# A change to a kernel

A Trainium2 kernel in Tile. Each change is traced through the code before it is run; then its result is given, and at the end why.

## The inputs

From the reference program:

~~~python
D_MODEL = 1024
BATCH = 1
SEQ = 512
DEPTH = 1
N_META = 16
BLOCK_Q = 128
DIFF_HEADS = 8
DIFF_HEAD_DIM = 64
DIFF_V_DIM = 2 * DIFF_HEAD_DIM
DIFF_QK = DIFF_HEADS * 2 * DIFF_HEAD_DIM
DIFF_WIDTH = DIFF_HEADS * DIFF_V_DIM
SB_HEADS = 16
SB_HEAD_DIM = 64
SB_WIDTH = SB_HEADS * SB_HEAD_DIM
IN_SIZES = [DIFF_QK, DIFF_QK, DIFF_WIDTH, DIFF_WIDTH,
            SB_WIDTH, SB_WIDTH, SB_WIDTH, SB_WIDTH,
            D_MODEL, D_MODEL]
IN_OFFSETS = [int(v) for v in np.cumsum(IN_SIZES)[:-1]]
N_IN = int(sum(IN_SIZES))
DN_ALPHA = (2.0 * DEPTH) ** 0.25
DN_BETA = (8.0 * DEPTH) ** -0.25
LN_EPS = 1e-5
RMS_EPS = 1e-5
kernel_name = 'hybrid_diffattn_stickbreaking_gated_merge'
_drawn_inputs = setup_inputs
def setup_inputs(seed: int = 0) -> dict:
    key = jax.random.key(seed)
    ks = jax.random.split(key, 14)
    f32 = jnp.float32
    x = jax.random.normal(ks[0], (BATCH, SEQ, D_MODEL), f32)
    meta_tokens = jax.random.normal(ks[1], (N_META, D_MODEL), f32)
    emb_ln_g = 1.0 + 0.02 * jax.random.normal(ks[2], (D_MODEL,), f32)
    emb_ln_b = 0.02 * jax.random.normal(ks[3], (D_MODEL,), f32)
    col_scale = np.concatenate([np.full((n,), DN_BETA if i in (2, 6) else 1.0, np.float32)
                                for i, n in enumerate(IN_SIZES)])
    w_in = jax.random.normal(ks[4], (DEPTH, D_MODEL, N_IN), f32) * (D_MODEL ** -0.5) * jnp.asarray(col_scale)
    b_gate = 0.01 * jax.random.normal(ks[5], (DEPTH, 2, D_MODEL), f32)
    diff_lambda = 0.1 * jax.random.normal(ks[6], (DEPTH, 4, DIFF_HEAD_DIM), f32)
    diff_subln_g = 1.0 + 0.02 * jax.random.normal(ks[7], (DEPTH, DIFF_V_DIM), f32)
    w_br_diff = jax.random.normal(ks[8], (DEPTH, DIFF_WIDTH, D_MODEL), f32) * (DIFF_WIDTH ** -0.5) * DN_BETA
    w_br_sb = jax.random.normal(ks[9], (DEPTH, SB_WIDTH, D_MODEL), f32) * (SB_WIDTH ** -0.5) * DN_BETA
    w_out = jax.random.normal(ks[10], (DEPTH, D_MODEL, D_MODEL), f32) * (D_MODEL ** -0.5) * DN_BETA
    ln_g = 1.0 + 0.02 * jax.random.normal(ks[11], (DEPTH, D_MODEL), f32)
    ln_b = 0.02 * jax.random.normal(ks[12], (DEPTH, D_MODEL), f32)
    return {'x': x, 'meta_tokens': meta_tokens, 'emb_ln_g': emb_ln_g, 'emb_ln_b': emb_ln_b,
            'w_in': w_in, 'b_gate': b_gate, 'diff_lambda': diff_lambda, 'diff_subln_g': diff_subln_g,
            'w_br_diff': w_br_diff, 'w_br_sb': w_br_sb, 'w_out': w_out, 'ln_g': ln_g, 'ln_b': ln_b}
def setup_inputs(seed=0):
    import zlib
    import numpy as np
    out = dict(_drawn_inputs(seed))
    spreads = {}
    factors = {'meta_tokens': 4.293,
     'emb_ln_g': 2.765,
     'emb_ln_b': 2.734,
     'b_gate': 34.679,
     'diff_lambda': 5.519,
     'diff_subln_g': 34.807,
     'ln_g': 7.984,
     'ln_b': 8.168}
    for name, (base, spread) in spreads.items():
        noise = np.random.default_rng([zlib.crc32(name.encode()), seed]).standard_normal(out[name].shape)
        drawn = base * np.exp(spread * noise) if base else spread * noise
        out[name] = __import__('jax').numpy.asarray(drawn.astype(out[name].dtype))
    for name, factor in factors.items():
        out[name] = (out[name] * factor).astype(out[name].dtype)
    return out
~~~

## The kernel

This version passes the check below. Parts that the changes do not touch are left out, as marked.

~~~python
from contextlib import ExitStack
import concourse.bass as bass
import concourse.tile as tile
from concourse import mybir
from concourse.bass import ds, ts
from concourse.masks import make_identity
from concourse._compat import with_exitstack
F32 = mybir.dt.float32
F32R = mybir.dt.float32r
BF16 = mybir.dt.bfloat16
AF = mybir.ActivationFunctionType
ALU = mybir.AluOpType
PSUM = bass.MemoryType.PSUM
P = 128
D = 1024
KT = D // P
S = 512
M = 16
L = M + S
NB = S // P
H2 = L // 2
EPS = 1e-5
LAM_INIT = 0.8 - 0.6
DN_ALPHA = 2.0 ** 0.25
NKEY = [M + P * (i + 1) for i in range(NB)]
AOFF = [0, 256, 640, 1152]
AW = 1792
ZOFF = [0, 144, 416, 816]
ZW = 1344
COL = dict(qd=0, kd=1024, vd=2048, gd=3072, qs=4096, ks=5120, vs=6144, gs=7168, md=8192, ms=9216)
ORDERED = [mybir.EngineType.PE, mybir.EngineType.DVE, mybir.EngineType.Activation, mybir.EngineType.Pool]
WARM = 14
TD = (0.85, 11.0, 14.5)
QOFF = [0, 96, 224, 352, 480]
LO, HI = slice(0, 64), slice(64, 128)
@with_exitstack
def hybrid_block_kernel(ctx: ExitStack, tc: tile.TileContext, x, meta, emb_g, emb_b, w_in, b_gate,
                        diff_lambda, subln_g, w_br_d, w_br_s, w_out, ln_g, ln_b, out):
    nc = tc.nc
    v, s, g, pe = nc.vector, nc.scalar, nc.gpsimd, nc.tensor
# ... lines 41 to 44 left out
    const = ctx.enter_context(tc.tile_pool(name="const", bufs=1))
    hpool = ctx.enter_context(tc.tile_pool(name="hT", bufs=1))
    wpool = ctx.enter_context(tc.tile_pool(name="w", bufs=3))
    ypool = ctx.enter_context(tc.tile_pool(name="y", bufs=1))
    gpool = ctx.enter_context(tc.tile_pool(name="g", bufs=6))
    early = ExitStack()
    apool = early.enter_context(tc.tile_pool(name="a", bufs=3))
    pj = ctx.enter_context(tc.tile_pool(name="pj", bufs=3, space=PSUM))
    psc = ctx.enter_context(tc.tile_pool(name="psc", bufs=2, space=PSUM))
    ptp = ctx.enter_context(tc.tile_pool(name="ptp", bufs=2, space=PSUM))
    pav = ctx.enter_context(tc.tile_pool(name="pav", bufs=1, space=PSUM))
    UNITS = [("d", h) for h in range(8)] + [("s", p) for p in range(8)]
    seq = [("qd", 0), ("qd", 1), ("kd", 0), ("vd", 0)]
    for u, (kind, n) in enumerate(UNITS):
        if u + 1 < len(UNITS):
            seq += [(x + UNITS[u + 1][0], UNITS[u + 1][1]) for x in "kv"]
            if u + 2 < len(UNITS):
                seq.append(("q" + UNITS[u + 2][0], UNITS[u + 2][1]))
            if kind == "s":
                seq += [("gd", n), ("gs", n)]
    seq += [("gd", 7), ("md", 0), ("md", 1), ("md", 2), ("gs", 7)]
    seq += [("md", j) for j in range(3, 8)] + [("BD", p) for p in range(4)] + [("ms", j) for j in range(4)]
    seq += [x for p in range(4) for x in ([("BS", p), ("ms", 4 + p)] if p < 2 else [("ms", 6), ("ms", 7), ("BS", 2)]
                                          if p == 2 else [("BS", 3)])]
    items, names, loads = [], [], []
    for n, (kind, i) in enumerate(seq):
        if kind in ("BD", "BS"):
            w = w_br_d if kind == "BD" else w_br_s
            (a11, a12), (a21, a22) = [[w[:, ts(k, 4), ts(2 * i + m, P)] for k in range(2)] for m in range(2)]
            o = len(loads)
            loads += [(a11, None), (a21, a11), (a21, a22), (a12, None), (a22, None)]
            items += [o, o + 1, (o + 2, o), o + 3, o + 2, o + 4, (None, o + 3)]
        elif n < 4:
            items += [None, None]
        else:
            c = COL[kind] + i * P
            items += [len(loads), len(loads) + 1]
            loads += [(w_in[:, ts(k, 4), c:c + P], None) for k in range(2)]
        names += [(kind, i)] * (len(items) - len(names))
    for c in range(2):
        loads += [(w_out[:, k, ts(c, 512)], None) for k in range(KT)]
    WOUT = len(loads) - 2 * KT
    left = [0] * len(loads)
    for item in items:
        for l in item if isinstance(item, tuple) else [item]:
            if l is not None:
                left[l] += 1
    for l in range(WOUT, len(loads)):
        left[l] = 1
    raw0 = ypool.tile([P, 4, KT, P], F32, tag="ys", name="raw0")
    raws, split, adds = {}, [], []
    rings = {False: ("raw", 6, []), True: ("rawa", 4, [])}
    state = {"l": 0, "h": 0, "sum": None, "n": 0}
    pools = {False: wpool}
    def first_load(n):
        kind, i = seq[n]
        nc.sync.dma_start(raw0[:, n], w_in[:, :, ds(COL[kind] + i * P, P)])
    def fetch(most=99):
        while state["l"] < len(loads) and most:
            l = state["l"]
            src, more = loads[l]
            tag, bufs, log = rings[more is not None]
            if len(log) >= bufs and left[log[-bufs]] or (more is not None) not in pools:
                return
            raw = pools[more is not None].tile([P, 4, P], F32, tag=tag, name=tag, bufs=bufs)
            nc.sync.dma_start(raw if l < WOUT else raw.rearrange("p a b -> p (a b)"), src)
            if more is not None:
                adds.append((state["n"], l, more))
            raws[l] = raw
            log.append(l)
            state["l"] += 1
            most -= 1
    def add_up(now):
        while adds and (now is None or adds[0][0] <= now):
            _, l, more = adds.pop(0)
            g.dma_start(raws[l], more, accum_op=ALU.add)
    def hi(h):
        assert len(split) == h
        item = items[h]
        for l in item if isinstance(item, tuple) else [item]:
            assert l not in [l for _, l, _ in adds], "not added up yet"
        if item is None:
            raw = raw0[:, h // 2, ts(h % 2, 4)]
        elif isinstance(item, tuple):
            first, second = item
            one = state["sum"] if first is None else raws[first]
            raw = one if first is None else pools[True].tile([P, 4, P], F32, tag="sum", name="sum", bufs=2)
            v.tensor_tensor(raw, one, raws[second], op=ALU.add)
            for l in item:
                if l is not None:
                    left[l] -= 1
            state["sum"] = raw
        else:
            raw = raws[item]
        wh, wl = [wpool.tile([P, 4, P], F32R, tag=w, name=w, bufs=6) for w in ("wh", "wl")]
        split.append((raw, wh, wl))
        s.copy(wh, raw)
    def lo(h, eng=v):
        raw, wh, wl = split[h]
        eng.tensor_tensor(wl, raw, wh.bitcast(F32), op=ALU.subtract)
        if isinstance(items[h], int):
            left[items[h]] -= 1
    AHEAD = 4
    def prep(h):
        state["n"] += 1
        add_up(state["n"] - 1)
        if h < len(items):
            hi(h)
            lo(h)
        fetch()
    def take(kind, i, count=2):
        h = state["h"]
        assert names[h:h + count] == [(kind, i)] * count, (names[h:h + count], kind, i)
        state["h"] += count
        return h
    def follow(ins, other):
        tc.add_manual_dep(ins, other.name, mybir.DependencyInfo(mybir.DependencyClass.NoSync, mybir.DependencyReason.DATA),
                          reason="order")
    def keep_order(first, engines=ORDERED):
        before = {}
        for ins in nc.cur_bb.bb.instructions[first:]:
            if ins.engine in engines:
                if ins.engine in before:
                    follow(ins, before[ins.engine])
                before[ins.engine] = ins
    start = ExitStack()
    sp = start.enter_context(tc.tile_pool(name="start", bufs=1))
    rp = start.enter_context(tc.tile_pool(name="startr", bufs=2))
    rows = sp.tile([16, P], F32, name="rows")
# ... lines 174 to 176 left out
    xts = [sp.tile([P, D], F32, name=f"xt{i}") for i in range(NB)]
    xns = [sp.tile([P, D], F32, name=f"xn{i}") for i in range(NB)]
    mt = sp.tile([P, D], F32, name="mt")[:M]
    small = sp.tile([P, 512], F32, name="small")
    rows2, lamb = small[:17, :P], small[:, P:P + 256].rearrange("p (a d) -> p a d", a=4)
    for o in (ts(0, 512), ts(1, 512)):
        nc.sync.dma_start(xts[0][:, o], x[0, ts(0, P), o])
    nc.sync.dma_start(xts[1], x[0, ts(1, P), :])
    nc.sync.dma_start(mt, meta)
    first_load(0)
    nc.sync.dma_start(xts[2], x[0, ts(2, P), :])
    first_load(1)
    nc.sync.dma_start(xts[3], x[0, ts(3, P), :])
    first_load(2)
    nc.sync.dma_start(rows2[0:16], b_gate[0].rearrange("a (k p) -> (a k) p", p=P))
    nc.sync.dma_start(rows2[16:17], subln_g)
    first_load(3)
    nc.sync.dma_start(lamb, diff_lambda[0].rearrange("a d -> (a d)").partition_broadcast(P))
    fetch(4)
    idents = const.tile([P, 192], F32, name="idents")
# ... lines 197 to 199 left out
    negone = const.tile([P, 1], F32, name="negone")
    g.memset(negone, -1.0)
    neghalf = const.tile([P, 1], F32, name="neghalf")
    g.memset(neghalf, -0.5)
    epsr = const.tile([P, 1], F32, name="epsr")
    g.memset(epsr, EPS)
    ones = sp.tile([P, P], F32, name="ones")
    g.memset(ones, 1.0 / P)
    onesm = const.tile([P, P], F32R, name="onesm")
    v.tensor_copy(onesm, ones)
    cols = const.tile([P, 33], F32, name="cols")
    g08 = const.tile([P, 1], F32, name="g08")
    nlam = const.tile([P, 1], F32, name="nlam")
    xmv = const.tile([P, NB, 2], F32, name="xmv")
    xrs = const.tile([P, NB], F32, name="xrs")
    hTh = hpool.tile([P, KT, 48 + L], F32R, tag="hTh", name="hTh")[:, :, 48:]
    hTl = hpool.tile([P, KT, 48 + L], F32R, tag="hTl", name="hTl")[:, :, 48:]
    neg = const.tile([P, M + P], F32, name="neg")
    g.memset(neg, 0.0)
    g.affine_select(neg, neg, pattern=[[-1, M + P]], compare_op=ALU.is_gt, fill=-1e30, base=M, channel_multiplier=1)
    def rstd_of(pool, var, rs, n):
        e = pool.tile([P, 1], F32, tag="lne", name="lne")
        g.tensor_tensor(e[:n], var, epsr[:n], op=ALU.add)
        g.tensor_tensor(rs, e[:n], neghalf[:n], op=ALU.pow)
    first = len(nc.cur_bb.bb.instructions)
    warm = pj.tile([P, 512], F32, tag="pj", name="warm")[:, :P]
    def fill(count):
        for n in range(count):
            pe.matmul(warm, ident, ident, start=True, stop=True)
    fill(WARM)
    av0 = pav.tile([P, 512], F32, tag="av", name="cp")
    pe.transpose(av0[:, :16], rows, ident[:16, :16])
    mmv = sp.tile([M, 2], F32, name="mmv")
    mrs = sp.tile([M, 1], F32, name="mrs")
    mn = sp.tile([M, D], F32, name="mn")
    stt, nmr = {}, {}
    def stats(i, c):
        if c == 0:
            stt[i] = rp.tile([P, 2, 6], F32, tag="lnst", name="lnst", bufs=5)
        xt, n = (xts[i], P) if i < NB else (mt, M)
        v.bn_stats(stt[i][:n, c, :], xt[:, ts(c, 512)])
    def rstd(i, shift=False):
        mv, rs, n = (xmv[:, i, :], xrs[:, i:i + 1], P) if i < NB else (mmv, mrs, M)
        v.bn_aggr(mv, stt[i][:n])
        rstd_of(rp, mv[:, 1:2], rs, n)
        if shift:
            nmr[i] = rp.tile([P, 1], F32, tag="nmr", name="nmr")
            g.tensor_tensor(nmr[i], mv[:, 0:1], negone, op=ALU.mult)
            g.tensor_tensor(nmr[i], nmr[i], rs, op=ALU.mult)
    def norm_s(i, o):
        s.activation(xns[i][:, o], xts[i][:, o], AF.Identity, scale=xrs[:, i:i + 1], bias=nmr[i])
    def norm_v(i, o):
        v.tensor_scalar(xns[i][:, o], xts[i][:, o], xmv[:, i, 0:1], xrs[:, i:i + 1], op0=ALU.subtract, op1=ALU.mult)
    def turn(i, tps, ks=range(KT)):
        for k in ks:
            pe.transpose(tps[k // 2][:, ts(2 * (k % 2) + i % 2, P)], xns[i][:, ts(k, P)], ident)
    A0 = [[apool.tile([P, S], F32R, tag=f"A{c}", name=f"A{c}") for c in range(2)] for n in range(2)]
    HEADS = ((0, LO, HI), (1, HI, LO))
    def q_hi(n):
        for c, own, _ in HEADS:
            s.activation(A0[n][c][own], pss[n][own], AF.Copy, scale=0.125)
    def q_lo(n):
        for c, own, oth in HEADS:
            a = A0[n][c]
            v.scalar_tensor_tensor(a[oth], pss[n][own], 0.125, a[own].bitcast(F32), op0=ALU.mult, op1=ALU.subtract)
    def banks(*of):
        return [pool.tile([P, 512], F32, tag=tag, name="bank") for pool, tag in of]
    PJ, SC, TP, AV = (pj, "pj"), (psc, "sc"), (ptp, "tp"), (pav, "av")
# ... lines 268 to 270 left out
    hF = ypool.tile([P, KT, L], F32, tag="yd", name="hF")
# ... lines 272 to 274 left out
    def scaled(b, k, eng=s):
        o, i = hF[:, k, ds(M + P * b, P)], tps[b // 2][k // 2][:, ts(2 * (k % 2) + b % 2, P)]
        if eng is s:
            s.activation(o, i, AF.Identity, scale=cols[:, k:k + 1], bias=cols[:, 8 + k:9 + k])
        else:
            v.tensor_scalar(o, i, cols[:, k:k + 1], cols[:, 8 + k:9 + k], op0=ALU.mult, op1=ALU.add)
    def query(n, o, w, k):
        pe.matmul(pss[n][:, ds(o, w)], raw0[:, n, k, :], hF[:, k, ds(M + o, w)], start=(k == 0), stop=(k == KT - 1))
    HALF = slice(M, M + 256), slice(M + 256, L)
    def high(half, k, copy):
        copy(hTh[:, k, HALF[half]], hF[:, k, HALF[half]])
    def low(half, k):
        o = HALF[half]
        v.tensor_tensor(hTl[:, k, o], hF[:, k, o], hTh[:, k, o].bitcast(F32), op=ALU.subtract)
    def norms(i):
        norm_v(i, X0)
        norm_v(i, X1)
    def stat(i):
        stats(i, 0)
        stats(i, 1)
        rstd(i, shift=(i == 0))
    def norm0():
        norm_v(0, X0)
        norm_s(0, X1)
        s.copy(cols[:, :16], av0[:, :16])
    def mnorm():
        v.tensor_scalar(mn, mt, mmv[:, 0:1], mrs, op0=ALU.subtract, op1=ALU.mult)
    def mturn():
        nonlocal tm
        tm, = banks(TP)
        for j in range(KT):
            pe.transpose(tm[:, ts(j, M)], mn[:, ts(j, P)], ident[:M, :M])
        pe.transpose(tm[:, 128:145], rows2, ident[:17, :17])
    def meta():
        o = hF[:, :, :M]
        tmv = tm[:, :KT * M].rearrange("p (k m) -> p k m", k=KT)
        v.tensor_tensor(o, tmv, cols[:, 0:8].unsqueeze(2).to_broadcast([P, KT, M]), op=ALU.mult)
        v.tensor_tensor(o, o, cols[:, 8:16].unsqueeze(2).to_broadcast([P, KT, M]), op=ALU.add)
    def low_meta():
        v.tensor_tensor(hTl[:, :, :M], hF[:, :, :M], hTh[:, :, :M].bitcast(F32), op=ALU.subtract)
    def more_banks():
        tps[1] += banks(SC, SC, TP)
    lsum = sp.tile([P, 2], F32, name="lsum")
    lscr = sp.tile([P, 64], F32, name="lscr")
    lexp = sp.tile([P, 2], F32, name="lexp")
    def lam0():
        for c in range(2):
            v.tensor_tensor_reduce(lscr, lamb[:, 2 * c, :], lamb[:, 2 * c + 1, :], 1.0, 0.0, ALU.mult, ALU.add,
                                   lsum[:, c:c + 1])
    def lam1():
        s.activation(lexp, lsum, AF.Exp)
    def lam2():
        v.tensor_scalar(nlam, lexp[:, 1:2], lexp[:, 0:1], -LAM_INIT, op0=ALU.subtract, op1=ALU.add)
    steps = dict(a=scaled, d=lambda b, k: scaled(b, k, v), x=lambda b, k: query(0, P * b, P, k),
                 y=lambda h, k: query(1, 256 * h, 256, k), s=lambda h, k: high(h, k, s.copy),
                 h=lambda h, k: high(h, k, v.tensor_copy), l=low, N=norms, S=stat)
# ... lines 331 to 335 left out
    def order(text):
        for step in text.split():
            if step in words:
                words[step]()
            else:
                steps[step[0]](*map(int, step[1:]))
# ... lines 342 to 351 left out
    def then():
        q_hi(1)
        q_lo(1)
# ... lines 355 to 357 left out
    def proj_tok(res, kind, i):
        n = take(kind, i)
        ps = pj.tile([P, 512], F32, tag="pj", name="ps")
# ... lines 361 to 370 left out
    def proj_pos(res, kind, i):
        n = take(kind, i)
        for c in range(2):
            ps = pj.tile([P, 512], F32, tag="pj", name="ps")
# ... lines 375 to 386 left out
    def gate(n, j, y):
        res = []
        yield from proj_tok(res, "g" + n, j)
        sg = gpool.tile([P, S], F32, tag="sg", name="sg")
        s.activation(sg, res[0], AF.Sigmoid)
        v.tensor_tensor(sg, res[0], sg, op=ALU.mult)
        g.tensor_tensor(y[:, j, :], sg, y[:, j, :], op=ALU.mult)
        yield 0.64
    sm = {}
    def merge_gate(c, j, t=None):
        res = []
        yield from proj_tok(res, "m" + "ds"[c], j)
        if t is None:
            t = gpool.tile([P, S], F32, tag="sg", name=f"sm{c}")
        s.activation(t, res[0], AF.Sigmoid, bias=cols[:, 16 + 8 * c + j:17 + 8 * c + j])
        sm[c, j] = t
        yield 0.64
    def run(proj, steps=()):
        steps, now = sorted(steps, key=lambda x: x[0]), 0.0
        for part in proj:
            for dt in part:
                now += dt
                while steps and steps[0][0] <= now:
                    steps.pop(0)[1]()
        for _, step in steps:
            step()
    with tc.tile_pool(name="att", bufs=1) as ap:
        apads = []
        for n in range(2):
            a = ap.tile([P, AW], F32, name=f"apad{n}")
# ... lines 417 to 420 left out
        for n in ("d", 0, 1):
            tails[n] = (ap.tile([P, P], F32R, name=f"v4{n}"), ap.tile([P, 32], F32R, name=f"a4{n}"))
            for t in tails[n]:
                g.memset(t.bitcast(F32), 0.0)
        keys = [[ap.tile([P, 2, L], F32R, name=f"k{c}{n}") for c in range(2)] for n in range(2)]
# ... lines 426 to 428 left out
        def stage_q(unit, kind, n):
            res = []
            yield from proj_tok(res, "q" + kind, n)
            ps = res[0]
            A = [apool.tile([P, S], F32R, tag=f"A{c}", name=f"A{c}") for c in range(2)]
            for c, own, oth in ((0, LO, HI), (1, HI, LO)):
                s.activation(A[c][own], ps[own], AF.Copy, scale=0.125)
                v.scalar_tensor_tensor(A[c][oth], ps[own], 0.125, A[c][own].bitcast(F32), op0=ALU.mult,
                                       op1=ALU.subtract)
            unit["A"] = A
            yield 0.64
        def stage_k(unit, kind, n):
            pss = []
            proj = proj_pos(pss, "k" + kind, n)
            K = keys[n % 2]
# ... lines 444 to 453 left out
        def stage_v(unit, kind, n):
            pss = []
            proj = proj_pos(pss, "v" + kind, n)
            vT = ap.tile([P, L], F32, tag="vT", name="vT")
            for m in range(2):
                while len(pss) == m:
                    yield next(proj, 0.33)
                s.copy(vT[:, ts(m, H2)], pss[m][:, :H2])
            unit["vT"] = vT
        def values(unit, kind):
            vT = unit["vT"]
            tv = ptp.tile([P, 512], F32, tag="tp", name="tv")
# ... lines 466 to 468 left out
            V = [ap.tile([P, 4, P], F32R, tag=f"v{c}", name=f"V{c}") for c in range(2)]
            t4 = ptp.tile([P, 512], F32, tag="tp", name="t4")[:M, :P]
            pe.transpose(t4, vT[:, 512:528], ident)
            if kind == "d":
                s.copy(V[0][:, :3, :], tvv[:, :3, :])
                v.tensor_tensor(V[1][:, :3, :], tvv[:, :3, :], V[0][:, :3, :].bitcast(F32), op=ALU.subtract)
                vf = ap.tile([P, P], F32, tag="vf", name="vf")
# ... lines 476 to 491 left out
        def logits(A, K, i):
            nk, q = NKEY[i], A[:, ts(i, P)]
            if 2 * nk <= 512:
                ps = psc.tile([P, 512], F32, tag="sc", name="sc")
                pe.matmul(ps[:, :2 * nk].rearrange("p (a n) -> p a n", a=2), q, K[:, :, :nk], start=True, stop=True)
                yield ps, 0, nk, ps[:, nk:2 * nk]
                return
            for k0, n in [(0, nk)] if nk <= 512 else [(0, H2), (H2, H2)]:
                ps = psc.tile([P, 512], F32, tag="sc", name="sc")
                for m in range(2):
                    pe.matmul(ps[:, :n], q, K[:, m, k0:k0 + n], start=(m == 0), stop=(m == 1))
                yield ps, k0, n, None
        def with_lo(lo, b, t):
            if lo is None:
                return b
            v.tensor_tensor(t, lo, b, op=ALU.add)
            return t
        def transposed(ta, a, head):
            def full(t, o, i, j):
                pe.transpose(t[:, o:o + P], a[:, AOFF[i] + j * P:AOFF[i] + (j + 1) * P], ident)
            def strip(t, o, i, rot=True):
                c = AOFF[i] + (i + 1) * P
                pe.transpose(t[:, ds(o if rot else o - 96, P)], a[:, c:c + P], turned if rot else ident)
            def split(t, w, n, o=0):
                h = ap.tile([P, w], F32R, tag=f"ah{n}", name=f"ah{n}")
                l = ap.tile([P, w], F32R, tag=f"al{n}", name=f"al{n}")
                s.copy(h, t[:, o:o + w])
                v.tensor_tensor(l, t[:, o:o + w], h.bitcast(F32), op=ALU.subtract)
                return h, l
            def part0():
                t0 = ptp.tile([P, 512], F32, tag="tp", name="t0")
                for i in range(4):
                    full(t0, i * P, i, 0)
                ta[0] = split(t0, 512, 0)
            def part1():
                t1 = ptp.tile([P, 512], F32, tag="tp", name="t1")
                strip(t1, 0, 0)
                strip(t1, 416, 3, rot=False)
                for i in range(1, 4):
                    full(t1, 32 + (i - 1) * P, i, 1)
                ta[1] = split(t1, 416, 1)
                a4, t4 = tails[head][1], t1[:M, 416:448]
                s.copy(a4[:M], t4)
                if head == "d":
                    s.copy(a4[64:64 + M], t4)
                v.tensor_tensor(a4[32:32 + M], t4, a4[:M].bitcast(F32), op=ALU.subtract)
            def part2():
                t2 = ptp.tile([P, 512], F32, tag="tp", name="t2")
# ... lines 540 to 545 left out
                if head == "d":
                    ta[3] = ap.tile([P, 160], F32, tag="ah3", name="af3")
# ... lines 548 to 552 left out
        def d_scores(unit, h):
            K = unit["K"]
            A = unit["A"]
            bias = ap.tile([P, L], F32, tag="bias", name="bias", bufs=2)
# ... lines 557 to 563 left out
            E = [ap.tile([P, ZW], F32, tag=f"e{c}", name=f"e{c}", bufs=2) for c in range(2)]
            mn = ap.tile([P, NB, 2, 2], F32, tag="mn", name="mn", bufs=2)
            zs = ap.tile([P, NB, 2], F32, tag="zs", name="zs", bufs=2)
            rz = ap.tile([P, NB, 2], F32, tag="rz", name="rz", bufs=2)
# ... lines 568 to 590 left out
        def d_values(unit, ta):
            (vh, vl), vf = unit["V"]
            v4, a4 = tails["d"]
            av = pav.tile([P, 512], F32, tag="av", name="av")
# ... lines 595 to 605 left out
            sq = ap.tile([P, S], F32, tag="sq", name="sq")
            s.activation(sq, av, AF.Square)
            sqh = gpool.tile([P, S], F32R, tag="sg", name="sqh")
            sql = gpool.tile([P, S], F32R, tag="sg", name="sql")
# ... lines 610 to 612 left out
        def d_norm(unit, h):
            av, sq = unit["av"], unit["sq"]
            ms = ptp.tile([P, 512], F32, tag="tp", name="ms")
            pe.matmul(ms, onesm, sq[0], start=True, stop=False)
            pe.matmul(ms, onesm, sq[1], start=False, stop=True)
            r = ap.tile([P, S], F32, tag="sq", name="r")
            s.activation(r, ms, AF.Ln, bias=epsr)
            s.activation(r, r, AF.Exp, scale=-0.5)
            state["exp"] = nc.cur_bb.bb.instructions[-1]
            v.scalar_tensor_tensor(ydT[:, h, :], av, g08, r, op0=ALU.mult, op1=ALU.mult)
        def s_scores(unit, c):
            K = unit["K"]
            A = unit["A"]
            a = apads[c]
            sg = ap.tile([P, ZW], F32, tag="e0", name="sgm", bufs=2)
            om = ap.tile([P, ZW], F32, tag="e1", name="om", bufs=2)
            for i in reversed(range(NB)):
                nk, z0 = NKEY[i], ZOFF[i]
                for n, (ps, k0, use, lo) in enumerate(logits(A[c], K[c], i)):
# ... lines 632 to 639 left out
                    follow(nc.cur_bb.bb.instructions[-1], state["exp"])
                    s.activation(sg[:, o], ps[:, :use], AF.Sigmoid)
                rev = om[:, z0:z0 + nk][:, ::-1]
                v.tensor_tensor_scan(rev, rev, rev, 1.0, ALU.mult, ALU.min)
                v.tensor_tensor(a[:, ds(AOFF[i], nk - 1)], sg[:, ds(z0, nk - 1)], om[:, ds(z0 + 1, nk - 1)],
                                op=ALU.mult)
                yield
        def s_values(unit, c, p, ta):
            V = unit["V"]
            v4, a4 = tails[c]
            own, oth = ((LO, HI), (HI, LO))[c]
            av = pav.tile([P, 512], F32, tag="av", name="av")
            pe.matmul(av, V[c][:, 0, :], ta[0][0], start=True, stop=False)
            pe.matmul(av[:, QOFF[4]:], v4, a4, start=False, stop=False)
            for j in range(1, 4):
                o = av[:, QOFF[j]:]
                pe.matmul(o, V[c][:, j, :], ta[j][0], start=False, stop=False)
                pe.matmul(o, V[c][:, j, :], ta[j][1], start=False, stop=False)
            pe.matmul(av, V[c][:, 0, :], ta[0][1], start=False, stop=True)
            half = ap.tile([P, S], F32, tag="sq", name="half")
            s.copy(half[own], av[oth])
            v.tensor_tensor(ysT[own, p, :], av[own], half[own], op=ALU.add)
        def keys_values(unit, kind, n):
            return [stage_k(unit, kind, n), stage_v(unit, kind, n)]
        def spread(gen, t0, dt, count):
            return [(t0 + dt * m, lambda: next(gen)) for m in range(count)]
        units = [{} for _ in UNITS]
        for n in range(2):
            units[n]["A"] = A0[n]
        run([stage_k(units[0], *UNITS[0])], [(2.7, then)])
        for half in range(2):
            prep(8 + half)
        run([stage_v(units[0], *UNITS[0])])
        ydT = ypool.tile([P, 8, S], F32, tag="yd", name="ydT")
        ysT = ypool.tile([P, 8, S], F32, tag="ys", name="ysT")
        keep_order(first)
        pending = []
        for u, (kind, n) in enumerate(UNITS):
            unit = units[u]
            last = u + 1 == len(UNITS)
            proj = [] if last else keys_values(units[u + 1], *UNITS[u + 1])
            if u + 2 < len(UNITS):
                proj.append(stage_q(units[u + 2], *UNITS[u + 2]))
            steps = pending + [(0.6, lambda unit=unit: values(unit, kind))]
            pending = []
            if kind == "d":
                ta = {}
                steps += spread(d_scores(unit, n), 0.0, TD[0], 10)
                parts = transposed(ta, apads[n % 2], "d")
                steps += [(TD[1] + 0.7 * m, f) for m, f in enumerate(parts)]
                steps.append((TD[2], lambda: d_values(unit, ta)))
                pending = [(3.0 if n < 7 else 1.0, lambda unit=unit, n=n: d_norm(unit, n))]
            else:
                if n == 0:
                    for a in apads:
                        for i in range(NB):
                            g.memset(a[:, ds(AOFF[i] + NKEY[i] - 1, 1)], 0.0)
                if last:
                    proj += [gate("d", n, ydT), merge_gate(0, 0), merge_gate(0, 1), merge_gate(0, 2), gate("s", n, ysT)]
                else:
                    proj += [gate("d", n, ydT), gate("s", n, ysT)]
                for c in range(2):
                    ta = {}
                    steps += spread(s_scores(unit, c), 4.4 * c + (2.0 if n == 0 and c == 0 else 0.0), 0.85, 5)
                    parts = transposed(ta, apads[c], c)
                    steps += [(7.0 + 6.5 * c + 0.7 * m, f) for m, f in enumerate(parts)]
                    steps.append((10.5 + 6.5 * c, lambda c=c, ta=ta: s_values(unit, c, n, ta)))
            run(proj, steps)
    early.close()
    first = len(nc.cur_bb.bb.instructions)
    lp = ctx.enter_context(tc.tile_pool(name="late", bufs=1))
    lr = ctx.enter_context(tc.tile_pool(name="later", bufs=2))
    pools[True] = lp
    LEFT, RIGHT = ts(0, 256), ts(1, 256)
    def operands(y):
        gh, gl = [lp.tile([P, 7, 4, 256], F32R, tag=n, name=n) for n in ("gh", "gl")]
        def part(i):
            a, b = y[:, i, :], y[:, i + 4, :]
            t = [lp.tile([P, 256], F32, tag="tmp", name="t", bufs=8) for n in range(4)]
            v.tensor_tensor(t[0], a[:, LEFT], a[:, RIGHT], op=ALU.subtract)
            v.tensor_tensor(t[2], a[:, RIGHT], b[:, RIGHT], op=ALU.subtract)
            v.tensor_tensor(t[1], t[2], a[:, LEFT], op=ALU.subtract)
            v.tensor_tensor(t[3], t[1], b[:, LEFT], op=ALU.add)
            for n, src in enumerate((a[:, LEFT], b[:, LEFT], b[:, RIGHT], *t)):
                s.copy(gh[:, n, i, :], src)
                v.tensor_tensor(gl[:, n, i, :], src, gh[:, n, i, :].bitcast(F32), op=ALU.subtract)
        return (gh, gl), [lambda i=i: part(i) for i in range(4)]
    def pair(kind, p, G, t, done):
        h = take(kind, p, 7)
        gh, gl = G
        of = [(pj, "pj")] * 3 if p % 2 == 0 else [(psc, "sc"), (psc, "sc"), (ptp, "tp")]
        x, z, y = [pool.tile([P, 512], F32, tag=tag, name="q")[:, :256] for pool, tag in of]
        u, z7, w, c11, c22, c21 = [lp.tile([P, 256], F32, tag="tmp", name="t", bufs=8) for n in range(6)]
        def product(q, bank, n, start=True):
            prep(h + q + AHEAD)
            _, wh, wl = split[h + q]
            for k in range(4):
                for m, (a, b) in enumerate(((wh, gh), (wh, gl), (wl, gh))):
                    pe.matmul(bank, a[:, k, :], b[:, n, k, :], start=start and k == 0 and m == 0, stop=k == 3 and m == 2,
                              skip_group_check=not start)
                yield 0.35
        yield from product(0, x, 0)
        s.copy(u, x)
        yield from product(1, z, 5)
        s.copy(z7, z)
        yield from product(2, x, 4, False)
        s.copy(w, x)
        yield from product(3, y, 1)
        v.tensor_tensor(c11, y, u, op=ALU.add)
        yield from product(4, x, 3, False)
        v.tensor_tensor(c22, z7, x, op=ALU.subtract)
        v.tensor_tensor(t[0][:, LEFT], t[0][:, LEFT], c11, op=ALU.mult)
        v.tensor_tensor(t[1][:, RIGHT], t[1][:, RIGHT], c22, op=ALU.mult)
        yield from product(5, z, 6, False)
        v.tensor_tensor(c21, z, w, op=ALU.subtract)
        v.tensor_tensor(t[1][:, LEFT], t[1][:, LEFT], c21, op=ALU.mult)
        done(1)
        yield from product(6, x, 2, False)
        v.tensor_tensor(t[0][:, RIGHT], x, t[0][:, RIGHT], op=ALU.mult)
        done(0)
    MD = [sm[0, j] if j < 3 else lp.tile([P, S], F32, tag="td", name="td", bufs=5) for j in range(8)]
    G, parts = operands(ydT)
    run([merge_gate(0, j, MD[j]) for j in range(3, 8)], [(0.3 + 5.4 * i, f) for i, f in enumerate(parts)])
    for p in range(4):
        run([pair("BD", p, G, MD[2 * p:2 * p + 2], lambda m: None)])
    SS = ypool.tile([P, KT, S], F32, tag="yd", name="ss")
    G, parts = operands(ysT)
    run([merge_gate(1, j, SS[:, j, :]) for j in range(4)], [(0.3 + 4.8 * i, f) for i, f in enumerate(parts)])
    MH = [None] * KT
    ML = ypool.tile([P, KT, S], F32R, tag="ys", name="ml")
    def merged(j):
        t = SS[:, j, :]
        v.tensor_tensor(t, t, MD[j], op=ALU.add)
        pool, tag, bufs = (gpool, "sg", 6) if j < 3 else (lp, "td", 5)
        MH[j] = pool.tile([P, S], F32R, tag=tag, name="mh", bufs=bufs)
        s.copy(MH[j], t)
        v.tensor_tensor(ML[:, j, :], t, MH[j].bitcast(F32), op=ALU.subtract)
    def split_out(c, k):
        l = WOUT + c * KT + k
        raw = raws[l].rearrange("p a b -> p (a b)")
        s.copy(WO[c][0][:, k, :], raw)
        v.tensor_tensor(WO[c][1][:, k, :], raw, WO[c][0][:, k, :].bitcast(F32), op=ALU.subtract)
        left[l] -= 1
        fetch()
    for p in range(4):
        steps = []
        if p == 2:
            run([merge_gate(1, j, SS[:, j, :]) for j in (6, 7)])
        if p == 3:
            WO = [[hpool.tile([P, KT, 512], F32R, tag=f"hT{x}", name=f"wo0{x}") for x in "hl"]]
            steps = [(1.5 + 1.2 * k, lambda k=k: split_out(0, k)) for k in range(6)]
        run([pair("BS", p, G, [SS[:, 2 * p + m, :] for m in range(2)], lambda m, p=p: merged(2 * p + m))], steps)
        if p < 2:
            run([merge_gate(1, 4 + p, SS[:, 4 + p, :])])
    def half(tag, name):
        return wpool.tile([P, 4, P], F32, tag=tag, name=name, bufs=6).rearrange("p a b -> p (a b)")
    vec, hrs = {}, [[None, None] for t in range(NB)]
    def load_half(c):
        tag = ("wh", "wl")[c]
        for name, src in (("eg", emb_g), ("eb", emb_b)):
            vec[name, c] = half({"eg": "wh", "eb": "wl"}[name], name)
            nc.sync.dma_start(vec[name, c], src[ts(c, 512)].partition_broadcast(P))
        for t in range(NB):
            hrs[t][c] = half(tag, "hr")
            nc.sync.dma_start(hrs[t][c], x[0, ts(t, P), ts(c, 512)])
    def residual(t, c):
        hr = hrs[t][c]
        v.scalar_tensor_tensor(hr, hr, xmv[:, t, 0:1], vec["eg", c], op0=ALU.subtract, op1=ALU.mult)
        v.scalar_tensor_tensor(hr, hr, xrs[:, t:t + 1], vec["eb", c], op0=ALU.mult, op1=ALU.add)
    load_half(0)
    for k in range(6, KT):
        split_out(0, k)
    load_half(1)
    residual(0, 0)
    WO.append([lp.tile([P, KT, 512], F32R, tag=f"g{x}", name=f"wo1{x}") for x in "hl"])
    lgb = ypool.tile([P, 2, D], F32, tag="yd", name="lgb")
    nc.scalar.dma_start(lgb[:, 0, :], ln_g[0].partition_broadcast(P))
    nc.scalar.dma_start(lgb[:, 1, :], ln_b[0].partition_broadcast(P))
    sts = [lr.tile([P, 4, 6], F32, tag="fst", name="fst", bufs=4) for t in range(NB)]
    for c in range(2):
        for t in range(NB):
            st, final = sts[t], t == NB - 1
            for o, w in [(0, 256), (256, 256)] if final and c else [(0, 512)]:
                r, hr = ds(o, w), hrs[t][c]
                ps = pj.tile([P, 512], F32, tag="pj", name="pso")[:, :w]
                for n, k in enumerate((0, 1, 2, 3, 4, 5, 7, 6)):
                    mh, ml = MH[k][:, ts(t, P)], ML[:, k, ts(t, P)]
                    wh, wl = WO[c][0][:, k, r], WO[c][1][:, k, r]
                    pe.matmul(ps, mh, wh, start=(n == 0), stop=False)
                    pe.matmul(ps, mh, wl, start=False, stop=False)
                    pe.matmul(ps, ml, wh, start=False, stop=(n == KT - 1))
                v.scalar_tensor_tensor(hr[:, r], hr[:, r], DN_ALPHA, ps, op0=ALU.mult, op1=ALU.add)
                w = 256 if final else 512
                for n in range(o // w, 2 if final and not c else o // w + 1):
                    v.bn_stats(st[:, (512 // w) * c + n, :], hr[:, ts(n, w)])
            if c == 0:
                split_out(1, 2 * t)
                split_out(1, 2 * t + 1)
                if t + 1 < NB:
                    residual(t + 1, 0)
                residual(t, 1)
                continue
            mv = lr.tile([P, 2], F32, tag="fmv", name="fmv")
            rs = lr.tile([P, 1], F32, tag="frs", name="frs")
            v.bn_aggr(mv, st[:, :4 if final else 2])
            rstd_of(lr, mv[:, 1:2], rs, P)
            def shift(c, o, w):
                a = hrs[t][c][:, ds(o, w)]
                v.scalar_tensor_tensor(a, a, mv[:, 0:1], lgb[:, 0, ds(512 * c + o, w)], op0=ALU.subtract, op1=ALU.mult)
            def scale(c, o, w):
                a = hrs[t][c][:, ds(o, w)]
                v.scalar_tensor_tensor(a, a, rs, lgb[:, 1, ds(512 * c + o, w)], op0=ALU.mult, op1=ALU.add)
            shift(0, 0, 512)
            if final:
                a = hrs[t][1][:, 256:]
                shift(1, 256, 256)
                s.mul(a, a, rs)
                g.tensor_tensor(a, a, lgb[:, 1, 768:], op=ALU.add)
            scale(0, 0, 512)
            shift(1, 0, 256 if final else 512)
            scale(1, 0, 256 if final else 512)
            for h in range(2):
                nc.sync.dma_start(out[0, ts(t, P), ts(h, 512)], hrs[t][h])
    keep_order(first, ORDERED + [mybir.EngineType.SP])
_INS = ['x', 'meta_tokens', 'emb_ln_g', 'emb_ln_b', 'w_in', 'b_gate', 'diff_lambda', 'diff_subln_g', 'w_br_diff',
        'w_br_sb', 'w_out', 'ln_g', 'ln_b']
_OUTS = [((1, 512, 1024), 'float32')]
def kernel(**inputs):
# ... lines 868 to 874 left out
    for name in _INS:
        a = _np.ascontiguousarray(inputs[name])
        arrays[f"in_{name}_dram"] = a
        args.append(nc.dram_tensor(f"in_{name}_dram", a.shape, _mybir.dt.from_np(a.dtype), kind="ExternalInput").ap())
    for i, (shape, dtype) in enumerate(_OUTS):
        dt = _mybir.dt.from_np(_np.dtype(dtype))
        args.append(nc.dram_tensor(f"out_{i}_dram", shape, dt, kind="ExternalOutput").ap())
    with _tile.TileContext(nc, schedule_with_timeline_sim=True) as tc:
        hybrid_block_kernel(tc, *args)
    r = _run(nc, [arrays], core_ids=[0])
    got = tuple(r.results[0][f"out_{i}_dram"] for i in range(len(_OUTS)))
    return got[0]
~~~

## The check

Each version is built for the chip and then run in the instruction-level simulator with its race detector on. The run must end, and the outputs must be finite and agree with the reference within bounds. A version can fail by a data race, a semaphore race, a deadlock, NaN or inf, wrong values, a read of memory that it has not written, or a refusal by the build. The simulator fills memory that was never written with NaN and refuses most reads of bytes that still belong to an earlier tile. Tile gives a tile its slot at its first write; tiles of one tag take their slots in the order in which the code first writes them, while other ready work may be reordered; a deadlock over slots is found when the kernel is built.

## Change 1, to the kernel above

~~~diff
--- before.py
+++ after.py
@@ -63,9 +63,8 @@
             if kind == "s":
                 seq += [("gd", n), ("gs", n)]
     seq += [("gd", 7), ("md", 0), ("md", 1), ("md", 2), ("gs", 7)]
-    seq += [("md", j) for j in range(3, 8)] + [("BD", p) for p in range(4)] + [("ms", j) for j in range(4)]
-    seq += [x for p in range(4) for x in ([("BS", p), ("ms", 4 + p)] if p < 2 else [("ms", 6), ("ms", 7), ("BS", 2)]
-                                          if p == 2 else [("BS", 3)])]
+    seq += [("md", j) for j in range(3, 8)] + [("ms", 0), ("ms", 1)] + [("BD", p) for p in range(4)]
+    seq += [("ms", j) for j in range(2, 7)] + [("BS", p) for p in range(3)] + [("ms", 7), ("BS", 3)]
     items, names, loads = [], [], []
     for n, (kind, i) in enumerate(seq):
         if kind in ("BD", "BS"):
@@ -92,9 +91,9 @@
     for l in range(WOUT, len(loads)):
         left[l] = 1
     raw0 = ypool.tile([P, 4, KT, P], F32, tag="ys", name="raw0")
-    raws, split, adds = {}, [], []
+    raws, split, sums, later = {}, [], {}, []
     rings = {False: ("raw", 6, []), True: ("rawa", 4, [])}
-    state = {"l": 0, "h": 0, "sum": None, "n": 0}
+    state = {"l": 0, "h": 0, "n": 0}
     pools = {False: wpool}
     def first_load(n):
         kind, i = seq[n]
@@ -109,33 +108,24 @@
             raw = pools[more is not None].tile([P, 4, P], F32, tag=tag, name=tag, bufs=bufs)
             nc.sync.dma_start(raw if l < WOUT else raw.rearrange("p a b -> p (a b)"), src)
             if more is not None:
-                adds.append((state["n"], l, more))
+                g.dma_start(raw, more, accum_op=ALU.add)
             raws[l] = raw
             log.append(l)
             state["l"] += 1
             most -= 1
-    def add_up(now):
-        while adds and (now is None or adds[0][0] <= now):
-            _, l, more = adds.pop(0)
-            g.dma_start(raws[l], more, accum_op=ALU.add)
+    def add(h):
+        first, second = items[h]
+        one = sums.pop(True) if first is None else raws[first]
+        raw = one if first is None else pools[True].tile([P, 4, P], F32, tag="sum", name="sum", bufs=2)
+        v.tensor_tensor(raw, one, raws[second], op=ALU.add)
+        for l in items[h]:
+            if l is not None:
+                left[l] -= 1
+        sums[h] = sums[True] = raw
     def hi(h):
         assert len(split) == h
         item = items[h]
-        for l in item if isinstance(item, tuple) else [item]:
-            assert l not in [l for _, l, _ in adds], "not added up yet"
-        if item is None:
-            raw = raw0[:, h // 2, ts(h % 2, 4)]
-        elif isinstance(item, tuple):
-            first, second = item
-            one = state["sum"] if first is None else raws[first]
-            raw = one if first is None else pools[True].tile([P, 4, P], F32, tag="sum", name="sum", bufs=2)
-            v.tensor_tensor(raw, one, raws[second], op=ALU.add)
-            for l in item:
-                if l is not None:
-                    left[l] -= 1
-            state["sum"] = raw
-        else:
-            raw = raws[item]
+        raw = raw0[:, h // 2, ts(h % 2, 4)] if item is None else sums.pop(h) if isinstance(item, tuple) else raws[item]
         wh, wl = [wpool.tile([P, 4, P], F32R, tag=w, name=w, bufs=6) for w in ("wh", "wl")]
         split.append((raw, wh, wl))
         s.copy(wh, raw)
@@ -147,11 +137,14 @@
     AHEAD = 4
     def prep(h):
         state["n"] += 1
-        add_up(state["n"] - 1)
         if h < len(items):
             hi(h)
             lo(h)
+        if h + 1 < len(items) and isinstance(items[h + 1], tuple):
+            add(h + 1)
         fetch()
+        while later and later[0][0] <= state["n"]:
+            later.pop(0)[1]()
     def take(kind, i, count=2):
         h = state["h"]
         assert names[h:h + count] == [(kind, i)] * count, (names[h:h + count], kind, i)
@@ -715,21 +708,23 @@
         gh, gl = [lp.tile([P, 7, 4, 256], F32R, tag=n, name=n) for n in ("gh", "gl")]
         def part(i):
             a, b = y[:, i, :], y[:, i + 4, :]
-            t = [lp.tile([P, 256], F32, tag="tmp", name="t", bufs=8) for n in range(4)]
-            v.tensor_tensor(t[0], a[:, LEFT], a[:, RIGHT], op=ALU.subtract)
-            v.tensor_tensor(t[2], a[:, RIGHT], b[:, RIGHT], op=ALU.subtract)
-            v.tensor_tensor(t[1], t[2], a[:, LEFT], op=ALU.subtract)
-            v.tensor_tensor(t[3], t[1], b[:, LEFT], op=ALU.add)
-            for n, src in enumerate((a[:, LEFT], b[:, LEFT], b[:, RIGHT], *t)):
-                s.copy(gh[:, n, i, :], src)
-                v.tensor_tensor(gl[:, n, i, :], src, gh[:, n, i, :].bitcast(F32), op=ALU.subtract)
+            t = lp.tile([P, 4, 256], F32, tag="tmp", name="t", bufs=2)
+            v.tensor_tensor(t[:, 0, :], a[:, LEFT], a[:, RIGHT], op=ALU.subtract)
+            v.tensor_tensor(t[:, 2, :], a[:, RIGHT], b[:, RIGHT], op=ALU.subtract)
+            v.tensor_tensor(t[:, 1, :], t[:, 2, :], a[:, LEFT], op=ALU.subtract)
+            v.tensor_tensor(t[:, 3, :], t[:, 1, :], b[:, LEFT], op=ALU.add)
+            for o, src in ((slice(0, 1), a[:, LEFT].unsqueeze(1)), (slice(1, 3), b.rearrange("p (a n) -> p a n", a=2)),
+                           (slice(3, 7), t)):
+                s.copy(gh[:, o, i, :], src)
+                v.tensor_tensor(gl[:, o, i, :], src, gh[:, o, i, :].bitcast(F32), op=ALU.subtract)
         return (gh, gl), [lambda i=i: part(i) for i in range(4)]
     def pair(kind, p, G, t, done):
         h = take(kind, p, 7)
         gh, gl = G
         of = [(pj, "pj")] * 3 if p % 2 == 0 else [(psc, "sc"), (psc, "sc"), (ptp, "tp")]
         x, z, y = [pool.tile([P, 512], F32, tag=tag, name="q")[:, :256] for pool, tag in of]
-        u, z7, w, c11, c22, c21 = [lp.tile([P, 256], F32, tag="tmp", name="t", bufs=8) for n in range(6)]
+        tmp = lp.tile([P, 4, 256], F32, tag="tmp", name="t", bufs=2)
+        u, z7, w = c11, c22, c21 = [tmp[:, n, :] for n in range(3)]
         def product(q, bank, n, start=True):
             prep(h + q + AHEAD)
             _, wh, wl = split[h + q]
@@ -759,21 +754,32 @@
         done(0)
     MD = [sm[0, j] if j < 3 else lp.tile([P, S], F32, tag="td", name="td", bufs=5) for j in range(8)]
     G, parts = operands(ydT)
-    run([merge_gate(0, j, MD[j]) for j in range(3, 8)], [(0.3 + 5.4 * i, f) for i, f in enumerate(parts)])
+    early_ms = [gpool.tile([P, S], F32, tag="sg", name="sm1") for j in range(2)]
+    run([merge_gate(0, j, MD[j]) for j in range(3, 8)] + [merge_gate(1, j, early_ms[j]) for j in range(2)],
+        [(0.3 + 7.5 * i, f) for i, f in enumerate(parts)])
     for p in range(4):
         run([pair("BD", p, G, MD[2 * p:2 * p + 2], lambda m: None)])
-    SS = ypool.tile([P, KT, S], F32, tag="yd", name="ss")
+    ss = ypool.tile([P, KT, S], F32, tag="yd", name="ss")
+    MS = early_ms + [ss[:, j, :] for j in range(2, 8)]
     G, parts = operands(ysT)
-    run([merge_gate(1, j, SS[:, j, :]) for j in range(4)], [(0.3 + 4.8 * i, f) for i, f in enumerate(parts)])
+    run([merge_gate(1, j, MS[j]) for j in range(2, 7)], [(0.3 + 5.5 * i, f) for i, f in enumerate(parts)])
     MH = [None] * KT
     ML = ypool.tile([P, KT, S], F32R, tag="ys", name="ml")
-    def merged(j):
-        t = SS[:, j, :]
-        v.tensor_tensor(t, t, MD[j], op=ALU.add)
+    def rounded(j):
         pool, tag, bufs = (gpool, "sg", 6) if j < 3 else (lp, "td", 5)
         MH[j] = pool.tile([P, S], F32R, tag=tag, name="mh", bufs=bufs)
-        s.copy(MH[j], t)
-        v.tensor_tensor(ML[:, j, :], t, MH[j].bitcast(F32), op=ALU.subtract)
+        s.copy(MH[j], MS[j])
+    def rest(j):
+        v.tensor_tensor(ML[:, j, :], MS[j], MH[j].bitcast(F32), op=ALU.subtract)
+    def merged(j):
+        wait = 6 if j < 6 else 1
+        if j < 6:
+            g.dma_start(MS[j], MD[j], accum_op=ALU.add)
+        else:
+            v.tensor_tensor(MS[j], MS[j], MD[j], op=ALU.add)
+        later.append((state["n"] + wait, lambda: rounded(j)))
+        later.append((state["n"] + wait + 1, lambda: rest(j)))
+        later.sort(key=lambda x: x[0])
     def split_out(c, k):
         l = WOUT + c * KT + k
         raw = raws[l].rearrange("p a b -> p (a b)")
@@ -783,14 +789,11 @@
         fetch()
     for p in range(4):
         steps = []
-        if p == 2:
-            run([merge_gate(1, j, SS[:, j, :]) for j in (6, 7)])
         if p == 3:
+            run([merge_gate(1, 7, MS[7])])
             WO = [[hpool.tile([P, KT, 512], F32R, tag=f"hT{x}", name=f"wo0{x}") for x in "hl"]]
-            steps = [(1.5 + 1.2 * k, lambda k=k: split_out(0, k)) for k in range(6)]
-        run([pair("BS", p, G, [SS[:, 2 * p + m, :] for m in range(2)], lambda m, p=p: merged(2 * p + m))], steps)
-        if p < 2:
-            run([merge_gate(1, 4 + p, SS[:, 4 + p, :])])
+            steps = [(0.8 + 1.6 * k, lambda k=k: split_out(0, k)) for k in range(5)]
+        run([pair("BS", p, G, MS[2 * p:2 * p + 2], lambda m, p=p: merged(2 * p + m))], steps)
     def half(tag, name):
         return wpool.tile([P, 4, P], F32, tag=tag, name=name, bufs=6).rearrange("p a b -> p (a b)")
     vec, hrs = {}, [[None, None] for t in range(NB)]
@@ -806,16 +809,21 @@
         hr = hrs[t][c]
         v.scalar_tensor_tensor(hr, hr, xmv[:, t, 0:1], vec["eg", c], op0=ALU.subtract, op1=ALU.mult)
         v.scalar_tensor_tensor(hr, hr, xrs[:, t:t + 1], vec["eb", c], op0=ALU.mult, op1=ALU.add)
+    for _, f in later:
+        f()
+    later.clear()
     load_half(0)
-    for k in range(6, KT):
+    for k in range(5, KT):
         split_out(0, k)
     load_half(1)
-    residual(0, 0)
     WO.append([lp.tile([P, KT, 512], F32R, tag=f"g{x}", name=f"wo1{x}") for x in "hl"])
     lgb = ypool.tile([P, 2, D], F32, tag="yd", name="lgb")
-    nc.scalar.dma_start(lgb[:, 0, :], ln_g[0].partition_broadcast(P))
-    nc.scalar.dma_start(lgb[:, 1, :], ln_b[0].partition_broadcast(P))
     sts = [lr.tile([P, 4, 6], F32, tag="fst", name="fst", bufs=4) for t in range(NB)]
+    MEANWHILE = [[lambda: residual(0, 0)] + [lambda k=k: split_out(1, k) for k in range(3)],
+                 [lambda: residual(1, 0)] + [lambda k=k: split_out(1, k) for k in range(3, 6)],
+                 [lambda: residual(2, 0)] + [lambda k=k: split_out(1, k) for k in range(6, 8)] + [lambda: residual(0, 1)],
+                 [lambda: residual(3, 0)] + [lambda t=t: residual(t, 1) for t in range(1, 3)],
+                 [lambda: residual(3, 1)], [], [], []]
     for c in range(2):
         for t in range(NB):
             st, final = sts[t], t == NB - 1
@@ -828,16 +836,17 @@
                     pe.matmul(ps, mh, wh, start=(n == 0), stop=False)
                     pe.matmul(ps, mh, wl, start=False, stop=False)
                     pe.matmul(ps, ml, wh, start=False, stop=(n == KT - 1))
+                if o == 0:
+                    for work in MEANWHILE[NB * c + t]:
+                        work()
+                    if t == 0 and c == 0:
+                        nc.scalar.dma_start(lgb[:, 0, :], ln_g[0].partition_broadcast(P))
+                        nc.scalar.dma_start(lgb[:, 1, :], ln_b[0].partition_broadcast(P))
                 v.scalar_tensor_tensor(hr[:, r], hr[:, r], DN_ALPHA, ps, op0=ALU.mult, op1=ALU.add)
                 w = 256 if final else 512
                 for n in range(o // w, 2 if final and not c else o // w + 1):
                     v.bn_stats(st[:, (512 // w) * c + n, :], hr[:, ts(n, w)])
             if c == 0:
-                split_out(1, 2 * t)
-                split_out(1, 2 * t + 1)
-                if t + 1 < NB:
-                    residual(t + 1, 0)
-                residual(t, 1)
                 continue
             mv = lr.tile([P, 2], F32, tag="fmv", name="fmv")
             rs = lr.tile([P, 1], F32, tag="frs", name="frs")
~~~

### Trace

1. Hunks in order.
- `seq`: ms0 and ms1 move before BD; ms2..ms6 sit between BD3 and BS0; ms7 sits before BS3.
- `adds` and `state["sum"]` give way to `sums` and `later`.
- `fetch` issues the Pool accumulate at once; `add(h)` does the tuple sums; `prep` calls `add(h + 1)` and drains `later`.
- `operands` and `pair`: tag "tmp" becomes [P,4,256], bufs=2.
- `early_ms`: two tiles of tag "sg". `MS` replaces `SS`. `merged` uses a Pool accumulating DMA for j<6, with `rounded` and `rest` delayed.
- `split_out(0, k)`: 5 in steps, 3 after. A flush of `later` comes before `load_half(0)`.
- `MEANWHILE` and the moved `lgb` loads.

2. Does `take` still match `names`? The runs take md3..md7, ms0, ms1; BD0..3; ms2..6; BS0, BS1, BS2; at p == 3 ms7; then BS3. The new `seq` lists exactly that. The bodies of `proj_tok` and `proj_pos` are left out; their interface is unchanged.

3. Are the tuple sums right? A pair's items are o, o+1, (o+2,o), o+3, o+2, o+4, (None,o+3).
- At prep(q1), `add(q2)` makes a "sum" tile = raws[o+2]+raws[o], stored under h and True. prep(q2) pops h for `hi`, and `lo` reads it through `split`.
- At prep(q5), `add(q6)` pops True and adds raws[o+3] in place. The q2 copy and subtract were emitted three preps earlier, so Tile orders the overwrite behind them.
- Counts: o is 2 (q0, add q2); o+2 is 2 (add q2, q4); o+3 is 2 (q3, add q6). Each reaches 0 only after its last reader is emitted. Two "sum" slots cover consecutive pairs.

4. Can `raws[...]` be missing now that the sum comes one prep earlier?
- Ring "raw" holds 6, and each pair uses three (o, o+3, o+4). The six before BD0's o are md7, ms0 and ms1 halves, freed one per prep, so BD0's three are loaded by the prep of ms0's first half.
- Middle: pair p+2's o follows p's q1; its o+3 and o+4 follow p's q5; "rawa" needs p's q1 and q4. All are a pair ahead of use.
- Last: ms7's halves need BS1's o and o+3, freed by q5; BS3's o needs BS1's o+4. BS3's o+3 and o+4 need BS2's o and o+3, freed by BS2's q5.
- Loads of `w_out`: number 0 follows BS2's o+4, 1 and 2 follow ms7, 3 follows BS3's q1, and 4 and 5 follow BS3's q5, prepared at product 1. Steps fall at 0.8, 2.4, 4.0, 5.6 and 7.2; products last 1.4, so step 4 is in product 5. Present. Later `split_out` calls free one slot and fetch, so 8..15 arrive in turn.

5. Does the immediate accumulate race with the load? `g.dma_start(raw, more, accum_op=ALU.add)` follows the SP load of the same tile. The Trainium skill warns that queues do not order DMAs and that the completion semaphore must be waited on; Tile records this write-after-write and emits that wait. Pool may stall there, but the slot readers that the load waits for are emitted earlier, which `left` guarantees. Queue order and slot order both follow the program, so no cycle forms.

6. "tmp": 4·256·4·2 = 8192 bytes, equal to the old 8·1024. In `part`, source shapes are [P,1,256], [P,2,256] and [P,4,256] against gh[:, 0:1], [1:3], [3:7]. The middle one is b LEFT then b RIGHT, the former indices 1 and 2; t keeps rows 0..3 as indices 3..6. Same operands.
In `pair`, the chained assignment makes c11 the same row as u, c22 as z7, c21 as w. Is any old value needed after its overwrite? u is read only by c11's add, z7 only by c22's, w only by c21's. Each output coincides exactly with its input, and each instruction has one PSUM input. Sound.

7. Slots of "sg", bufs 6. Live after the units: MD0..2. ms0 and ms1 make five. The gates' own tiles have finished by then. BS0 calls `done(1)` then `done(0)`; at prep number n+6 `rounded(1)` takes the sixth slot. MH0 needs a free one: MD1 and MD0 were last read by the accumulating DMAs emitted earlier. MH2 comes after `merged(2)`, when MD2 is also done. No tile waits for a later instruction.
"td", bufs 5: MD3..7 fill it; MH3 follows `merged(3)`; MH5 and MH4 follow `merged(5)` and `merged(4)`; MH7 and MH6 follow the vector adds. Each finds a released slot.

8. Is `g.dma_start(MS[j], MD[j], accum_op=ALU.add)` legal and ordered? Both are fp32 [P,512] in SBUF; the Trainium skill ties accumulate to GpSimd-issued DMA, which this is. The skill also warns that an accumulate reads and later writes its destination, so nothing else may touch it between. Writers before are the two DVE multiplies of each half, emitted before `done(m)`: t[1] gets c22 and c21 before `done(1)`, t[0] gets c11 and x before `done(0)`. Readers after are `rounded` and `rest`, for which Tile waits. Each MS[j] gets one accumulate, on its own range of `ss` or its own tile.

9. `later`: keys n+wait and n+wait+1, sorted, so `rounded(j)` always precedes `rest(j)`; `j` is bound per call of `merged`. Middle trip: `merged(5)` at N gives `rounded(5)` at N+6, inside BS3. Last: `merged(7)` before product 6, `merged(6)` after it; the flush before `load_half(0)` empties what remains. Thus every MH and ML[:, j] is written before the output matmuls. ML takes tag "ys" after `operands(ysT)` has finished reading.

10. Are parts of `ss` read unwritten? Rows 0 and 1 are never written, but MS[0] and MS[1] are `early_ms`; rows 2..7 get a sigmoid before their multiply. `ss` replaces ydT after all parts ran; `lgb` replaces `ss` after the flush.
`WO[0]` replaces hT after ms7's matmuls, the last readers, are emitted.

11. `MEANWHILE` has eight entries, index NB*c+t. residual(t,0) runs at index t, before that t's update. residual(0,1) is at 2, (1,1) and (2,1) at 3, (3,1) at 4: each before its c=1 use. split_out(1, 0..7) is complete at index 2, before WO[1] is read at index 4. `lgb` is loaded at index 0, before `shift` at index 4. The final tile's second chunk has o=256 and skips the list. "wh" still holds eg0, four hr and eg1; "wl" eb0, eb1 and four hr: six each.

12. No fault was found on the printed lines. The riskiest new access is the accumulating DMA onto MS[j] with MD[j]'s slot reused for MH; it closes because `merged` is emitted after both multiplies and `rounded` runs after it, with Tile's dependencies between them. The forecast is a pass, the remaining doubt being the builder's handling of the SBUF-to-SBUF accumulate.

Verdict before the run: it passes the check (chance of passing: 87 in 100).

### Result

The version passed the check. It also gave the right result on a Trainium2 chip.

## Why change 1 passed

A near version read memory that it had not written, or went out of bounds:

~~~text
RuntimeError: Attempt to read data for sbuf tensor ml_7950 (id: 1066) accessed memory that's potentially conflicting with
  - ysT_610 (line 667, id: 94)
~~~

From that version to this one:

~~~diff
--- before.py
+++ after.py
@@ -810,6 +810,6 @@
         v.scalar_tensor_tensor(hr, hr, xmv[:, t, 0:1], vec["eg", c], op0=ALU.subtract, op1=ALU.mult)
         v.scalar_tensor_tensor(hr, hr, xrs[:, t:t + 1], vec["eb", c], op0=ALU.mult, op1=ALU.add)
-    rounded(6)
-    rest(6)
+    for _, f in later:
+        f()
     later.clear()
     load_half(0)
~~~

The riskiest place is the tail of `later`. `merged(7)` runs after product 5 of BS3, before product 6. With N as the count before BS3, `state["n"]` is then N+6, so `rounded(7)` is due at N+7 and `rest(7)` at N+8. Product 6 makes the last `prep` of the pair, at N+7, which runs `rounded(7)`. `merged(6)` then queues `rounded(6)` for N+8 and `rest(6)` for N+9. No `prep` follows, so three calls remain: `rest(7)`, `rounded(6)` and `rest(6)`. The loop `for _, f in later: f()` runs all three, in that order.

The near version ran only `rounded(6)` and `rest(6)`, then `later.clear()`. `rest(7)` was dropped, so `ML[:, 7, :]` was never written, yet the output matmuls read it as `ml`. `ML` takes tag "ys" from `ysT`, and the message names exactly that pair: a read of `ml_7950` meeting bytes of `ysT_610`. That index 7 is the slice is derived from the counts; the message does not give it.

The deciding rule comes from the code: each delayed call must run before `later.clear()`. The stated check refuses most reads of an earlier tile's bytes. The passing version's simulator run and its run on a chip agree with this.

The trace in hindsight. Step 9 decided it: "the flush before `load_half(0)` empties what remains". It did not count the remainder, which is `rest(7)`, `rounded(6)` and `rest(6)`; step 12 ranked the accumulating DMA as riskier, while the near version failed at the flush.

Step 8 is false in "Each MS[j] gets one accumulate": only `j < 6` do, six in all; `MS[6]` and `MS[7]` are added by `v.tensor_tensor`, as step 7 has it.

Step 2 left the bodies of `proj_tok` and `proj_pos` unread, and step 4's account of the ms stretches leans on `proj_tok`, which `merge_gate` runs; the free per `prep` itself is printed, in `lo`. The result settles step 12's doubt over the SBUF-to-SBUF accumulate, in the simulator and in the chip run.

To carry over. When work is deferred on a counter, count which calls are still queued after the last tick and check that the flush runs every one before the queue is cleared and the tiles are read.
